# Output projection started inside the last RWKV pair on the tensor engine, with the shift-state transposes moved to other PSUM banks

A Trainium2 kernel in raw Bass, reviewed for correctness before it was run.

## The reference

~~~python
import jax, jax.numpy as jnp
from jax import lax
import numpy as np
D_MODEL = 2048
BATCH = 1
SEQ = 256
DEPTH = 1
DEC_BATCH = 8
DEC_SEQ = 8
PAST_LEN = 2048
PAGE_SIZE = 128
MIX_WIDTH = D_MODEL
POOL_WIDTH = MIX_WIDTH // 2
POOL_WINDOWS = (2, 4, 8, 16)
POOL_GROUP = POOL_WIDTH // len(POOL_WINDOWS)
POOL_BUF = max(POOL_WINDOWS) - 1
RWKV_WIDTH = MIX_WIDTH - POOL_WIDTH
HEAD_DIM = 64
N_HEADS = RWKV_WIDTH // HEAD_DIM
DECAY_LORA = 64
AAA_LORA = 64
GATE_LORA = 160
SHIFT_WIDTH = 3 * RWKV_WIDTH + DECAY_LORA + AAA_LORA + GATE_LORA
PROJ_WIDTH = POOL_WIDTH + SHIFT_WIDTH
LNX_EPS = 64e-5
RMS_EPS = 1e-6
N_EXPERTS = 16
N_EXPERT_GROUPS = 4
EXPERTS_PER_GROUP = N_EXPERTS // N_EXPERT_GROUPS
TOP_K = 2
GROUP_SCORE_K = 2
D_EXPERT = D_MODEL // 2
MOE_BLOCK = 128
kernel_name = "hybrid_pool_rwkv7_moe_adaln_step"
def _rmsnorm(x, g):
    xf = x.astype(jnp.float32)
    return xf * lax.rsqrt(jnp.mean(xf * xf, -1, keepdims=True) + RMS_EPS) * g.astype(jnp.float32)
def _ada_norm(x, g, shift, scale):
    h = _rmsnorm(x, g) * (1.0 + scale[:, None, :].astype(jnp.float32)) + shift[:, None, :].astype(jnp.float32)
    return h.astype(x.dtype)
def _pool_mixer(p, buf, pos0, w_pool, scale):
    B, L, _ = p.shape
    ext = jnp.concatenate([buf.astype(p.dtype), p], 1)
    cs = jnp.concatenate([jnp.zeros((B, 1, POOL_WIDTH), jnp.float32),
                          jnp.cumsum(ext.astype(jnp.float32), 1)], 1)
    end = cs[:, POOL_BUF + 1:]
    pos = pos0 + jnp.arange(L)
    pf = p.astype(jnp.float32)
    outs = []
    for gi, win in enumerate(POOL_WINDOWS):
        sl = slice(gi * POOL_GROUP, (gi + 1) * POOL_GROUP)
        s0 = POOL_BUF + 1 - win
        wsum = end[..., sl] - cs[:, s0:s0 + L, sl]
        cnt = jnp.minimum(pos + 1, win).astype(jnp.float32)[None, :, None]
        pooled = wsum / cnt - pf[..., sl]
        outs.append(jnp.einsum('blc,cd->bld', pooled, w_pool[gi].astype(jnp.float32)))
    y = jnp.concatenate(outs, -1) * scale.astype(jnp.float32)
    return y.astype(p.dtype), ext[:, -POOL_BUF:]
def _rwkv7(z, shift_prev, S0, mu, w0, w2, a0, a2, g2, k_k, k_a, r_k, lnx_w, lnx_b):
    B, L, _ = z.shape
    f32 = jnp.float32
    zf = z.astype(f32)
    zprev = jnp.concatenate([shift_prev.astype(f32)[:, None], zf[:, :-1]], 1)
    zs = zf + (zprev - zf) * mu.astype(f32)
    o = 3 * RWKV_WIDTH
    r = zs[..., :RWKV_WIDTH]
    k = zs[..., RWKV_WIDTH:2 * RWKV_WIDTH]
    v = zs[..., 2 * RWKV_WIDTH:o]
    wd = zs[..., o:o + DECAY_LORA]
    ad = zs[..., o + DECAY_LORA:o + DECAY_LORA + AAA_LORA]
    gd = zs[..., o + DECAY_LORA + AAA_LORA:]
    w = -jax.nn.softplus(-(w0.astype(f32) + jnp.tanh(wd) @ w2.astype(f32))) - 0.5
    a = jax.nn.sigmoid(a0.astype(f32) + ad @ a2.astype(f32))
    g = jax.nn.sigmoid(gd) @ g2.astype(f32)
    heads = lambda t: t.reshape(B, L, N_HEADS, HEAD_DIM)
    kk = heads(k * k_k.astype(f32))
    kk = kk / jnp.maximum(jnp.sqrt(jnp.sum(kk * kk, -1, keepdims=True)), 1e-12)
    k = k * (1.0 + (a - 1.0) * k_a.astype(f32))
    decay = jnp.exp(-jnp.exp(w))
    tm = lambda t: jnp.moveaxis(t, 1, 0)
    seqs = (tm(heads(r)), tm(heads(decay)), tm(heads(k)), tm(heads(v)), tm(-kk), tm(kk * heads(a)))
    def step(S, inp):
        rt, wt, kt, vt, at, bt = inp
        sa = jnp.einsum('bhij,bhj->bhi', S, at)
        S = S * wt[:, :, None, :] + sa[..., None] * bt[:, :, None, :] + vt[..., None] * kt[:, :, None, :]
        return S, jnp.einsum('bhij,bhj->bhi', S, rt)
    S_fin, ys = lax.scan(step, S0.astype(f32), seqs)
    y = jnp.moveaxis(ys, 0, 1)
    mean = jnp.mean(y, -1, keepdims=True)
    var = jnp.mean(jnp.square(y - mean), -1, keepdims=True)
    y = ((y - mean) * lax.rsqrt(var + LNX_EPS)).reshape(B, L, RWKV_WIDTH) * lnx_w.astype(f32) + lnx_b.astype(f32)
    bonus = jnp.sum(heads(r * k * r_k.astype(f32)), -1, keepdims=True) * heads(v)
    y = (y + bonus.reshape(B, L, RWKV_WIDTH)) * g
    return y.astype(z.dtype), S_fin, z[:, -1]
def _moe(h, w_router, b_router, w_gate, w_up, w_down):
    T, D = h.shape
    f32 = jnp.float32
    scores = jax.nn.sigmoid(jnp.einsum('td,de->te', h, w_router).astype(f32))
    sel = scores + b_router.astype(f32)
    gscore = jnp.sum(lax.top_k(sel.reshape(T, N_EXPERT_GROUPS, EXPERTS_PER_GROUP), GROUP_SCORE_K)[0], -1)
    gbest = jnp.argmax(gscore, -1)
    in_group = (jnp.arange(N_EXPERTS) // EXPERTS_PER_GROUP)[None, :] == gbest[:, None]
    _, idx = lax.top_k(jnp.where(in_group, sel, -jnp.inf), TOP_K)
    wts = jnp.take_along_axis(scores, idx, 1)
    wts = wts / jnp.sum(wts, -1, keepdims=True)
    A = T * TOP_K
    e_flat = idx.reshape(A)
    tok_flat = jnp.repeat(jnp.arange(T, dtype=jnp.int32), TOP_K)
    w_flat = wts.reshape(A)
    order = jnp.argsort(e_flat, stable=True)
    e_sorted = e_flat[order]
    counts = jnp.bincount(e_flat, length=N_EXPERTS)
    start = jnp.cumsum(counts) - counts
    padded = (counts + MOE_BLOCK - 1) // MOE_BLOCK * MOE_BLOCK
    pend = jnp.cumsum(padded)
    pstart = pend - padded
    dest = pstart[e_sorted] + (jnp.arange(A) - start[e_sorted])
    n_blocks = -(-(A + N_EXPERTS * (MOE_BLOCK - 1)) // MOE_BLOCK)
    R = n_blocks * MOE_BLOCK
    row_tok = jnp.zeros((R,), jnp.int32).at[dest].set(tok_flat[order])
    row_w = jnp.zeros((R,), f32).at[dest].set(w_flat[order])
    block_e = jnp.searchsorted(pend, jnp.arange(n_blocks) * MOE_BLOCK, side='right')
    block_e = jnp.minimum(block_e, N_EXPERTS - 1)
    def run_block(args):
        toks, e = args
        xb = h[toks]
        act = jax.nn.silu(xb @ w_gate[e]) * (xb @ w_up[e])
        return act @ w_down[e]
    yb = lax.map(run_block, (row_tok.reshape(n_blocks, MOE_BLOCK), block_e))
    y = yb.reshape(R, D) * row_w[:, None].astype(yb.dtype)
    return jnp.zeros_like(h).at[row_tok].add(y.astype(h.dtype))
def _trunk(x, c, st_wkv, st_pool, st_shift, pos0, prm):
    B, L, D = x.shape
    new_wkv, new_pool, new_shift = [], [], []
    for l in range(DEPTH):
        mod = jnp.einsum('bd,dk->bk', jax.nn.silu(c), prm['w_ada'][l]) + prm['b_ada'][l]
        sh_a, sc_a, gt_a, sh_m, sc_m, gt_m = jnp.split(mod, 6, axis=-1)
        h = _ada_norm(x, prm['norm1_g'][l], sh_a, sc_a)
        proj = jnp.einsum('bld,dp->blp', h, prm['w_in'][l])
        y_pool, buf = _pool_mixer(proj[..., :POOL_WIDTH], st_pool[l], pos0, prm['w_pool'][l], prm['pool_scale'][l])
        y_rwkv, S_fin, sh = _rwkv7(proj[..., POOL_WIDTH:], st_shift[l], st_wkv[l], prm['mu_shift'][l],
                                   prm['w0'][l], prm['w2'][l], prm['a0'][l], prm['a2'][l], prm['g2'][l],
                                   prm['k_k'][l], prm['k_a'][l], prm['r_k'][l], prm['lnx_w'][l], prm['lnx_b'][l])
        mix = jnp.einsum('blm,md->bld', jnp.concatenate([y_pool, y_rwkv], -1), prm['w_out'][l])
        x = x + (gt_a[:, None, :] * mix).astype(x.dtype)
        h2 = _ada_norm(x, prm['norm2_g'][l], sh_m, sc_m)
        ff = _moe(h2.reshape(B * L, D), prm['w_router'], prm['b_router'],
                  prm['w_gate'][l], prm['w_up'][l], prm['w_down'][l]).reshape(B, L, D)
        x = x + (gt_m[:, None, :] * ff).astype(x.dtype)
        new_wkv.append(S_fin.astype(x.dtype))
        new_pool.append(buf.astype(x.dtype))
        new_shift.append(sh.astype(x.dtype))
    y = _rmsnorm(x, prm['final_g']).astype(x.dtype)
    return y, jnp.stack(new_wkv), jnp.stack(new_pool), jnp.stack(new_shift)
def setup_inputs(seed: int = 0) -> dict:
    key = jax.random.key(seed)
    k = jax.random.split(key, 32)
    f32 = jnp.float32
    D = D_MODEL
    nrm = lambda kk, shape, s: jax.random.normal(kk, shape, f32) * s
    return {
        'x_prompt': nrm(k[0], (BATCH, SEQ, D), 1.0),
        'x_sample': nrm(k[1], (DEC_BATCH, DEC_SEQ, D), 1.0),
        'state_wkv': nrm(k[2], (DEPTH, DEC_BATCH, N_HEADS, HEAD_DIM, HEAD_DIM), 0.3),
        'state_pool': nrm(k[3], (DEPTH, DEC_BATCH, POOL_BUF, POOL_WIDTH), 1.0),
        'state_shift': nrm(k[4], (DEPTH, DEC_BATCH, SHIFT_WIDTH), 1.0),
        'c_prompt': nrm(k[5], (BATCH, D), 1.0),
        'c_sample': nrm(k[6], (DEC_BATCH, D), 1.0),
        'w_ada': nrm(k[7], (DEPTH, D, 6 * D), 0.5 * D ** -0.5),
        'b_ada': nrm(k[8], (DEPTH, 6 * D), 0.02),
        'norm1_g': 1.0 + nrm(k[9], (DEPTH, D), 0.02),
        'norm2_g': 1.0 + nrm(k[10], (DEPTH, D), 0.02),
        'w_in': nrm(k[11], (DEPTH, D, PROJ_WIDTH), D ** -0.5),
        'w_pool': nrm(k[12], (DEPTH, len(POOL_WINDOWS), POOL_GROUP, POOL_GROUP), POOL_GROUP ** -0.5),
        'pool_scale': 1.0 + nrm(k[13], (DEPTH, POOL_WIDTH), 0.1),
        'mu_shift': jax.random.uniform(k[14], (DEPTH, SHIFT_WIDTH), f32, 0.0, 1.0),
        'w0': jax.random.uniform(k[15], (DEPTH, RWKV_WIDTH), f32, -4.0, 0.0),
        'w2': nrm(k[16], (DEPTH, DECAY_LORA, RWKV_WIDTH), 0.1 * DECAY_LORA ** -0.5),
        'a0': nrm(k[17], (DEPTH, RWKV_WIDTH), 0.1),
        'a2': nrm(k[18], (DEPTH, AAA_LORA, RWKV_WIDTH), 0.1 * AAA_LORA ** -0.5),
        'g2': nrm(k[19], (DEPTH, GATE_LORA, RWKV_WIDTH), GATE_LORA ** -0.5),
        'k_k': 0.85 + nrm(k[20], (DEPTH, RWKV_WIDTH), 0.05),
        'k_a': 1.0 + nrm(k[21], (DEPTH, RWKV_WIDTH), 0.05),
        'r_k': nrm(k[22], (DEPTH, RWKV_WIDTH), 0.1),
        'lnx_w': 1.0 + nrm(k[23], (DEPTH, RWKV_WIDTH), 0.02),
        'lnx_b': nrm(k[24], (DEPTH, RWKV_WIDTH), 0.02),
        'w_out': nrm(k[25], (DEPTH, MIX_WIDTH, D), MIX_WIDTH ** -0.5),
        'w_router': nrm(k[26], (D, N_EXPERTS), D ** -0.5),
        'b_router': nrm(k[27], (N_EXPERTS,), 0.01),
        'w_gate': nrm(k[28], (DEPTH, N_EXPERTS, D, D_EXPERT), D ** -0.5),
        'w_up': nrm(k[29], (DEPTH, N_EXPERTS, D, D_EXPERT), D ** -0.5),
        'w_down': nrm(k[30], (DEPTH, N_EXPERTS, D_EXPERT, D), D_EXPERT ** -0.5),
        'final_g': 1.0 + nrm(k[31], (D,), 0.02),
    }
def reference(x_prompt, x_sample, state_wkv, state_pool, state_shift, c_prompt, c_sample,
              w_ada, b_ada, norm1_g, norm2_g, w_in, w_pool, pool_scale, mu_shift,
              w0, w2, a0, a2, g2, k_k, k_a, r_k, lnx_w, lnx_b, w_out,
              w_router, b_router, w_gate, w_up, w_down, final_g):
    prm = dict(w_ada=w_ada, b_ada=b_ada, norm1_g=norm1_g, norm2_g=norm2_g, w_in=w_in, w_pool=w_pool,
               pool_scale=pool_scale, mu_shift=mu_shift, w0=w0, w2=w2, a0=a0, a2=a2, g2=g2,
               k_k=k_k, k_a=k_a, r_k=r_k, lnx_w=lnx_w, lnx_b=lnx_b, w_out=w_out,
               w_router=w_router, b_router=b_router, w_gate=w_gate, w_up=w_up, w_down=w_down,
               final_g=final_g)
    B = x_prompt.shape[0]
    dt = x_prompt.dtype
    z_wkv = jnp.zeros((DEPTH, B, N_HEADS, HEAD_DIM, HEAD_DIM), dt)
    z_pool = jnp.zeros((DEPTH, B, POOL_BUF, POOL_WIDTH), dt)
    z_shift = jnp.zeros((DEPTH, B, SHIFT_WIDTH), dt)
    y_prompt, wkv_p, pool_p, shift_p = _trunk(x_prompt, c_prompt, z_wkv, z_pool, z_shift, 0, prm)
    y_sample, wkv_s, pool_s, shift_s = _trunk(x_sample, c_sample, state_wkv, state_pool, state_shift, PAST_LEN, prm)
    return (y_prompt, y_sample, wkv_p, pool_p, shift_p, wkv_s, pool_s, shift_s)
_drawn_inputs = setup_inputs
def setup_inputs(seed=0):
    import zlib
    import numpy as np
    out = dict(_drawn_inputs(seed))
    spreads = {}
    factors = {'w2': 3.873, 'lnx_w': 12.434, 'lnx_b': 13.619, 'final_g': 8.276, 'norm2_g': 3.215}
    for name, (base, spread) in spreads.items():
        noise = np.random.default_rng([zlib.crc32(name.encode()), seed]).standard_normal(out[name].shape)
        drawn = base * np.exp(spread * noise) if base else spread * noise
        out[name] = __import__('jax').numpy.asarray(drawn.astype(out[name].dtype))
    for name, factor in factors.items():
        out[name] = (out[name] * factor).astype(out[name].dtype)
    return out
~~~

## The kernel before

This version passed the check below.

Parts that the change does not touch are left out, as marked.

~~~python
from contextlib import ExitStack
import concourse.bass as bass
from concourse import mybir
from concourse.alu_op_type import AluOpType as ALU
ACT = mybir.ActivationFunctionType
AX = mybir.AxisListType
F32 = mybir.dt.float32
I32 = mybir.dt.int32
U32 = mybir.dt.uint32
P = 128
D = 2048
KT = D // P
NP_TOK, NB, NL = 256, 8, 8
T = NP_TOK + NB * NL
TILES = [(0, 128), (128, 128), (256, 64)]
NC9 = 1 + NB
WIN = (2, 4, 8, 16)
BUF = 15
PW = 1024
RW = 1024
HD = 64
PAIRS = RW // P
SH = 3 * RW + 64 + 64 + 160
PROJ = PW + SH
C = 64
NCH = T // C
EXT = BUF + NP_TOK
EXTS = BUF + NL
ZS = 1 + NL
ZW = 1 + NP_TOK + NB * ZS
NE, NG, EPG = 16, 4, 4
FE = 1024
FT = FE // P
UNIT = 4096
SLOT = 64
MAXB = NE + (2 * T - 1) // SLOT
RMS_EPS, LNX_EPS = 1e-6, 64e-5
DECAY = 0.6065306597126334
K_MU, K_W0, K_A0, K_KK, K_KA, K_RK, K_LW, K_LB = 0, 3, 4, 5, 6, 7, 8, 9
R_PS, R_G1, R_G2, R_MUT = 80, 88, 104, 120
NROW = 123
NADA = 6 * KT
SH_A, SC_A, GT_A, SH_M, SC_M, GT_M = (k * KT for k in range(6))
# ... lines 44 to 70 left out
def build(nc, A, O):
    ctx = ExitStack()
    with ctx:
        def sb(name, shape, dt=F32, scope=None):
            return (scope or ctx).enter_context(nc.sbuf_tensor(name, shape, dt))
        own = {}
        def sem(name, scope=None):
            handle = (scope or ctx).enter_context(nc.semaphore(name))
            own.setdefault(id(scope), []).append(handle)
            return handle
        PS = ctx.enter_context(nc.psum_tensor("PS", [P, 8, 512], F32))
        ident = sb("ident", [P, P])
        eps = sb("eps", [P, 2])
        PT = sb("PT", [P, P])
# ... lines 85 to 119 left out
def phase_a(nc, A, O, sb, sem, sc, G):
# ... lines 121 to 123 left out
    with ExitStack() as es:
# ... lines 125 to 145 left out
        def _(sp):
            sp.dma_start(crow[0:1, :], A["c_prompt"]).then_inc(ld_c, 16)
            sp.dma_start(crow[1:NC9, :], A["c_sample"]).then_inc(ld_c, 16)
            for u in range(2):
                sp.dma_start(abuf[:, u], w_ada[u, :, :, 0:512]).then_inc(ld_a[u], 16)
# ... lines 151 to 154 left out
            for name, at, r0, n in rows:
                sp.dma_start(prow[at:at + n, :], A[name][0, r0 * P:(r0 + n) * P].rearrange("(r c) -> r c", c=P)
                             ).then_inc(ld_p, 16)
            sp.dma_start(prow[R_MUT + 2:R_MUT + 3, 0:32], A["mu_shift"][0:1, 26 * P:SH]).then_inc(ld_p, 16)
            with sp.Fori(1, 8) as i:
                for u in range(2):
# ... lines 161 to 165 left out
        def _(act):
# ... lines 167 to 172 left out
            act.wait_ge(ld_c, 32)
            nc.scalar.activation(junk[0:NC9, :], crow[:, :], ACT.Sigmoid).then_inc(sil_a, 1)
            act.wait_ge(cs_ready, 1)
            for i, (t0, n) in enumerate(TILES):
# ... lines 177 to 251 left out
        def _(ve):
            o = Order(ve, ve_seq)
            nc.vector.memset(prow[:, :], 0.0).then_inc(prow_zero, 1)
            ve.wait_ge(sil_a, 1)
            nc.vector.tensor_tensor(crow[:, :], crow[:, :], junk[0:NC9, :], ALU.mult).then_inc(cs_ready, 1)
            ve.wait_ge(t_c, 1)
            o.did(nc.vector.memset(silT[:, :, :], 0.0))
# ... lines 259 to 338 left out
F_PREP, F_TOK, F_MM, F_LEVEL, F_G, F_U, F_ST, F_SCAN, F_END = 11, 3, 3, 1, 1, 1, 1, 4, 2
N_DVE, N_POOL = 41, 10
NPRE = 11
LEVELS = 5
def phase_b(nc, A, O, sb, sem, sc, G):
# ... lines 344 to 349 left out
    W = [PS[:, 4 + b, :] for b in range(4)]
    with ExitStack() as es:
# ... lines 352 to 354 left out
        EW = EXT + NB * EXTS
# ... lines 356 to 389 left out
        st, stl, pout = late[:, 1920:1984], late[:, 1984:2048], t("pout", [C, P])
        zlast = t("zlast", [P, 27, NC9])
        (k_iota, k_masks, k_zero, pre_mm, pre_ev, w_used, pool_in, pooled_ok, t_pool, t_pt, ptok_ok, ld_wp,
         ld_lora, ld_sraw, ld_a2) = s(
# ... lines 394 to 396 left out
        wu, h_ok, n_own, ln_ev, ssm_ok = s("wu0 wu1 wu2"), *s("h_ok n_own ln_ev ssm_ok")
        (t_s0, s0_ev, l_q, l_a, l_g, lev, z_ev, z_done, pc_ok, t_ss, sq_ok, ss_ev, t_bs, rk_ok, bs_ev, bk_ok, bk2_ok,
         ra_ok, t_tok, tok_ev, t_mm, mm_ev, mm2_ev, abd_ok, rst, t_z, z_cp, t_e, t_t, inv_ok, bd_ok, a_half,
         a_cp, a_turn, a_red, t_sg, sg_ev, t_g, g_ev, t_u, u_ev, u_ev2, t_st, st_ok, t_y, uvx_ok, t_sf, sf_ok, t_so,
         so_ev, yt_ev, t_mn, yc_ok, t_vr, vr_ev, fin, cs_ok, cse_ok, e_ok, k2_ok, out_w, a_own, v_own, p_own, t_sh,
         sh_ev, out_p, mix_ev, ptok_ev, ext_ok, ext_used, lzs_ok, lora_ok) = s(
            "t_s0 s0_ev l_q l_a l_g lev z_ev z_done pc_ok t_ss sq_ok ss_ev t_bs rk_ok bs_ev bk_ok bk2_ok "
            "ra_ok t_tok tok_ev t_mm mm_ev mm2_ev abd_ok rst t_z z_cp t_e t_t inv_ok bd_ok a_half "
            "a_cp a_turn a_red t_sg sg_ev t_g g_ev t_u u_ev u_ev2 t_st st_ok t_y uvx_ok t_sf sf_ok t_so "
            "so_ev yt_ev t_mn yc_ok t_vr vr_ev fin cs_ok cse_ok e_ok k2_ok out_w a_own v_own p_own t_sh "
            "sh_ev out_p mix_ev ptok_ev ext_ok ext_used lzs_ok lora_ok")
        shrow = abuf[0:NC9].rearrange("p u k n -> p (u k n)")
        state_in = A["state_wkv"][0].rearrange("b h i j -> (h i) b j")
        state_out = O["wkv_s"][0].rearrange("(q b) h i j -> b i q h j", b=2)
        prompt_out = O["wkv_p"][0, 0].rearrange("h i j -> i h j")
        RKV = [PW + j * RW for j in range(3)]
        LORA = PW + 3 * RW
        pre_cols = [(k * P, P) for k in range(8)] + [(LORA, P), (LORA + P, P), (LORA + 2 * P, 32)]
        WBASE = [16 * len(range(j, NPRE, 3)) for j in range(3)]
        UBASE = [len(range(j, NPRE, 3)) for j in range(3)]
# ... lines 417 to 419 left out
        def mix_out(act, g):
            act.wait_ge(t_pool, g + 1)
            for m_ in range(2):
                m = nc.scalar.activation(catT[:, 2 * g + m_, :], W[m_][:, 0:T], ACT.Copy,
                                         scale=PT[:, R_PS + 2 * g + m_:R_PS + 2 * g + m_ + 1])
            m.then_inc(mix_ev, 1)
# ... lines 426 to 458 left out
        def _(sp):
# ... lines 460 to 464 left out
                sp.wait_ge(wu[q % 3], q // 3)
                sp.dma_start(wbuf[:, q % 3, :, 0:n], w_in[:, :, c0:c0 + n]).then_inc(ld_w[q % 3], 16)
            for j in range(3):
                sp.wait_ge(wu[j], UBASE[j])
                sp.dma_start(wbuf[:, j], w_in[:, :, RKV[j]:RKV[j] + P]).then_inc(ld_w[j], 16)
            with sp.Fori(0, PAIRS - 1) as i:
                for j in range(3):
                    sp.wait_ge(wu[j], UBASE[j] + 1 + i)
                    sp.dma_start(wbuf[:, j], w_in[:, :, bass.ds(RKV[j] + (i + 1) * P, P)]).then_inc(ld_w[j], 16)
                for ch in range(2):
                    for u in range(2):
                        sp.wait_ge(a_half, 4 * i + 2 * ch + u + 1)
                        sp.dma_start(abuf[:, u], w_ada[u, :, :, bass.ds((2 * i + ch + 9) * 512, 512)]
                                     ).then_inc(ld_a2[u], 16)
            for u in range(2):
                sp.wait_ge(a_half, 4 * (PAIRS - 1) + u + 1)
                sp.dma_start(abuf[:, u], w_ada[u, :, :, 23 * 512:24 * 512]).then_inc(ld_a2[u], 16)
            for j in range(4):
                if j < 3:
                    sp.wait_ge(wu[j], UBASE[j] + PAIRS)
                sp.dma_start(G["wo"][:, j], G["w_out"][:, :, j * P:(j + 1) * P]).then_inc(G["s_wo"][j], 16)
            sp.wait_ge(sh_ev, 1)
            for dst, r0, nr in (("shift_p", 0, 1), ("shift_s", 1, NB)):
                sp.dma_start(O[dst][0], shrow[r0:r0 + nr, 0:SH]).then_inc(shift_out, 16)
        @block.gpsimd
        def _(pool):
            for t_, n in ((mrow, 0), (mcol, 1)):
                for h in range(2):
                    nc.gpsimd.iota(t_[64 * h:64 * h + 64, :], pattern=[[0, 2], [n, C]], base=0,
                                   channel_multiplier=1 - n).then_inc(k_iota, 1)
            for h in range(2):
                nc.gpsimd.iota(bmask_i[64 * h:64 * h + 64, :], pattern=[[-8, NB]], base=0,
                               channel_multiplier=1).then_inc(k_iota, 1)
            pool.wait_ge(k_iota, 6)
            for x_ in (ext, rmask, ra, abd, invt, uv, vp, z3, lz, g2b, lg2, w2a2, zlast):
                nc.gpsimd.memset(x_ if x_ is ext else x_[:], 1.0 if x_ is rmask else 0.0).then_inc(p_own, 1)
            pool.wait_ge(p_own, 13)
            for r in half:
                nc.gpsimd.tensor_copy(ident2[r, :], ident[r, r]).then_inc(p_own, 1)
                pool.wait_ge(p_own, 14 + (r is half[1]))
            nc.gpsimd.memset(rmask[:, 0:NP_TOK:C], 0.0)
            nc.gpsimd.memset(rmask[:, NP_TOK:T:NL], 0.0)
            for g, w in enumerate(WIN):
# ... lines 508 to 518 left out
            for hf in range(2):
# ... lines 520 to 523 left out
                pool.sem_inc(ptok_ok, 1)
            def pair(i, last):
                o = Order(pool, p_own, 15 + i * N_POOL)
                earlier(pool, t_y, i)
# ... lines 528 to 537 left out
                pool.wait_ge(cs_ok, i + 1)
                earlier(pool, fin, i)
                nc.gpsimd.tensor_tensor(cse[:, :], cs[:, :], sg[:, :], ALU.subtract).then_inc(cse_ok, 1)
                pool.wait_ge(lev, 3 * i + 2)
                pool.sem_inc(past_pool, 1)
                o.did(nc.gpsimd.tensor_scalar(ka[:, :], aa[:, :], pc[:, K_KA:K_KA + 1], pomk[:, 0:1], ALU.mult, ALU.add))
                o.settle()
                pool.wait_ge(z_done, i + 1)
                nc.gpsimd.tensor_tensor(k2[:, :], zk[:, :], ka[:, :], ALU.mult).then_inc(k2_ok, 1)
                pool.wait_ge(k2_ok, i + 1)
# ... lines 548 to 552 left out
                pool.sem_inc(bk2_ok, 1)
                if not last:
                    n = i + 1
                    pool.wait_ge(l_g, i + 1)
# ... lines 557 to 573 left out
                    for h in range(2):
                        pool.dma_start(state_out[b, :, :, at(2 * i + h), :], so[C * b:C * b + C, :, h:h + 1, :]
                                       ).then_inc(out_w, 16)
                pool.dma_start(prompt_out[:, at(2 * i, 2), :],
                               pout[:, :].rearrange("p (h j) -> p h j", h=2)).then_inc(out_w, 16)
                assert o.n == N_POOL, o.n
            pair(0, False)
            with pool.Fori(1, PAIRS - 1) as i:
                pair(i, False)
            pair(PAIRS - 1, True)
            pool.wait_ge(out_w, 16 * 5 * PAIRS)
            pool.wait_ge(out_p, 16 * 5)
        @block.tensor
        def _(pe):
            def project(j, k, i):
                if k == 0:
                    pe.wait_ge(ld_w[j], WBASE[j] + 16 * (i + 2))
                    pe.wait_ge(z_done, i + 1)
                m = nc.tensor.matmul(PS[:, j, 0:T], wbuf[:, j, k, :], hT[:, k, :], start=(k == 0), stop=(k == KT - 1))
                if k == KT - 1:
                    m.then_inc(wu[j], 1)
            def pool_mix(g):
                pe.wait_ge(pooled_ok, g + 1)
                pe.wait_ge(ld_wp, 16)
                for m_ in range(2):
                    for k in range(2):
                        m = nc.tensor.matmul(W[m_][:, 0:T], wp[:, g, k, m_ * P:(m_ + 1) * P], pooled[:, k, :],
                                             start=(k == 0), stop=(k == 1))
                m.then_inc(t_pool, 1)
            for q in range(NPRE):
                c0, n = pre_cols[q]
                pe.wait_ge(ld_w[q % 3], 16 * (q // 3 + 1))
                if q >= 4:
                    pe.wait_ge(pre_ev, q - 3)
                for k in range(KT):
                    if q == 0 and k % 4 == 0:
                        pe.wait_ge(h_ok, k // 4 + 1)
                    m = nc.tensor.matmul(PS[0:n, q % 4, 0:T], wbuf[:, q % 3, k, 0:n], hT[:, k, :],
                                         start=(k == 0), stop=(k == KT - 1))
                m.then_inc(wu[q % 3], 1)
                if 1 <= q <= 8:
                    pe.wait_ge(pool_in, q)
                    if q == 5:
# ... lines 617 to 620 left out
                    if q > 2:
                        pe.wait_ge(mix_ev, q // 2 - 1)
                    pool_mix(q // 2 - 1)
            pe.wait_ge(ptok_ok, 2)
            pe.wait_ge(mix_ev, 4)
            pe.wait_ge(lora_ok, 1)
            for j in range(3):
                pe.wait_ge(ld_w[j], WBASE[j] + 16)
                pe.wait_ge(pre_ev, NPRE)
                for k in range(KT):
                    m = nc.tensor.matmul(PS[:, j, 0:T], wbuf[:, j, k, :], hT[:, k, :], start=(k == 0), stop=(k == KT - 1))
                m.then_inc(wu[j], 1)
            def ada(i, ch, u):
                pe.wait_ge(ld_a2[u], 16 * (2 * i + ch + 1))
                if u == 0:
                    earlier(pe, a_red, 2 * i + ch)
                ada_half(nc, PS[:, 3, :], silT, abuf, u).then_inc(a_half, 1)
            def turn(i, ch):
                pe.wait_ge(a_cp, 2 * i + ch + 1)
                ada_turn(nc, PS[:, 3, :], asum, ident).then_inc(a_turn, 1)
            def pair(i, last):
                units = iter([] if last else [(j, k) for j in (1, 0, 2) for k in range(KT)])
                def fill(n):
                    for _, (j, k) in zip(range(n), units):
                        project(j, k, i)
                earlier(pe, yc_ok, i)
                earlier(pe, so_ev, i, 2)
                pe.wait_ge(ld_sraw, 16 * i + 16)
                for q in range(4):
                    m = nc.tensor.transpose(W[0][:, q * P:(q + 1) * P], sraw[:, 2 * q:2 * q + 2, :], ident[:, :])
                m.then_inc(t_s0, 1)
                pe.wait_ge(ld_lora, 64 * i + 64)
                nc.tensor.matmul(W[1][:, 0:T], w2a2[:, 0, :], lwa[:, :], start=True, stop=True).then_inc(l_q, 1)
                nc.tensor.matmul(W[2][:, 0:T], w2a2[:, 1, :], lwa[:, :], start=True, stop=True).then_inc(l_a, 1)
                earlier(pe, ln_ev, i, 2)
                nc.tensor.matmul(W[3][:, 0:T], g2a[:, :], lg1[:, :], start=True, stop=False)
                nc.tensor.matmul(W[3][:, 0:T], g2b[:, :], lg2[:, :], start=False, stop=True).then_inc(l_g, 1)
                ada(i, 0, 0)
                pe.wait_ge(sq_ok, i + 1)
                pe.wait_ge(s0_ev, i + 1)
                nc.tensor.matmul(W[0][:, 0:T], onesb[:, :], tb[:, :], start=True, stop=True).then_inc(t_ss, 1)
                ada(i, 0, 1)
                fill(F_PREP)
                pe.wait_ge(rk_ok, i + 1)
                pe.wait_ge(lev, 3 * i + 1)
                nc.tensor.matmul(W[1][:, 0:T], onesb[:, :], rk[:, :], start=True, stop=True).then_inc(t_bs, 1)
                pe.wait_ge(z_done, i + 1)
                pe.wait_ge(ssm_ok, i + 1)
                pe.wait_ge(lev, 3 * i + 3)
                for c in range(NCH):
                    dst = W[0][:, c * P:(c + 1) * P] if c < 4 else W[3][:, P:2 * P]
                    nc.tensor.transpose(dst, vp[:, c * C:c * C + P], ident[:, :])
                pe.wait_ge(bk_ok, i + 1)
                pe.wait_ge(bk2_ok, i + 1)
                for c in range(NCH):
                    dst = W[2][:, c * P:(c + 1) * P] if c < 4 else W[3][:, 0:P]
                    m = nc.tensor.transpose(dst, bk[:, c].rearrange("p x t -> p (x t)"), ident[:, :])
                m.then_inc(t_tok, 1)
# ... lines 679 to 687 left out
                def each(bank, left, right, start, stop):
                    for c in range(NCH):
                        for h, r in enumerate(half):
                            m = nc.tensor.matmul(W[bank][r, c * C:(c + 1) * C], left(c, h), right(c, h),
                                                 start=(start and c == 0), stop=(stop and c == NCH - 1),
                                                 skip_group_check=True)
                    return m
# ... lines 695 to 701 left out
                for n in range(1, LEVELS + 1):
                    pe.wait_ge(inv_ok, 6 * i + n)
                    if n == 1:
                        pe.wait_ge(abd_ok, i + 1)
                    else:
                        pe.wait_ge(mm_ev, i + 1)
                        turned()
                    each(3, lambda c, h: abd[:, c, h, :], lambda c, h: inv[:, c, :], True, True).then_inc(t_z, 1)
                    if n == 1:
                        fill(F_LEVEL)
                    elif n == 2:
                        turn(i, 0)
                    elif n <= 4:
                        ada(i, 1, n - 3)
                    pe.wait_ge(z_cp, 5 * i + n)
# ... lines 717 to 728 left out
                m.then_inc(t_sg, 1)
                each(2, lambda c, h: mm[:, c, h, 1, :], lambda c, h: uv[:, c, half[h]], True, False)
                pe.wait_ge(sg_ev, i + 1)
                for h, r in enumerate(half):
                    m = nc.tensor.matmul(W[2][r, 4 * C:5 * C], sgy[:, 1, :], ident[:, r], start=False, stop=False,
                                         skip_group_check=True)
                m.then_inc(t_g, 1)
                for h, r in enumerate(half):
                    nc.tensor.matmul(W[3][r, 4 * C:5 * C], ident[:, r], sgy[:, 0, :], start=True, stop=False,
                                     skip_group_check=True)
                turn(i, 1)
                pe.wait_ge(bd_ok, 6 * i + 6)
                for c in range(4):
                    now = (0, 4) if c == 0 else (c,)
                    if c:
                        pe.wait_ge(st_ok, 4 * i + c)
                        for h, r in enumerate(half):
                            m = nc.tensor.matmul(W[2][r, c * C:(c + 1) * C], ra[:, c, h, 1, :], st[:, :], start=False,
                                                 stop=(c == 3), skip_group_check=True)
                        m.then_inc(t_g, 1)
                        for h, r in enumerate(half):
                            nc.tensor.matmul(W[3][r, c * C:(c + 1) * C], st[:, :], ra[:, c, h, 0, :], start=False,
                                             stop=False, skip_group_check=True)
                    fill(F_G)
                    pe.wait_ge(g_ev, 4 * i + c + 1)
                    for x_ in now:
                        for h, r in enumerate(half):
                            m = nc.tensor.matmul(W[0][r, x_ * C:(x_ + 1) * C], invt[:, x_, h, :], gs_[:, x_, :],
                                                 start=(c == 0 and x_ == 0), stop=(c == 3), skip_group_check=True)
                    m.then_inc(t_u, 1)
                    fill(F_U)
# ... lines 760 to 765 left out
                    for x_ in now:
                        for h, r in enumerate(half):
                            m = nc.tensor.matmul(W[3][r, x_ * C:(x_ + 1) * C], uv[:, x_, r], mm[:, x_, h, 0, :],
                                                 start=False, stop=(c == 3), skip_group_check=True)
                    if c < 3:
                        fill(F_ST)
# ... lines 772 to 780 left out
                pe.wait_ge(sf_ok, i + 1)
                pe.sem_inc(past_pe, 1)
                nc.tensor.transpose(W[2][0:C, 0:P], st[:, :], ident[:, :])
                for q in range(4):
                    m = nc.tensor.transpose(W[1][:, q * P:(q + 1) * P], sfin[:, 2 * q:2 * q + 2, :], ident[:, :])
                m.then_inc(t_so, 1)
                fill(F_END)
                pe.wait_ge(yt_ev, i + 1)
                nc.tensor.matmul(W[0][:, 0:T], onesd[:, :], yw[:, :], start=True, stop=True).then_inc(t_mn, 1)
                fill(KT * 3)
                pe.wait_ge(yc_ok, i + 1)
                nc.tensor.matmul(W[3][:, 0:T], onesd[:, :], tb[:, :], start=True, stop=True).then_inc(t_vr, 1)
            pair(0, False)
            with pe.Fori(1, PAIRS - 1) as i:
                pair(i, False)
            pair(PAIRS - 1, True)
            pe.wait_ge(yc_ok, PAIRS)
            pe.wait_ge(so_ev, 2 * PAIRS)
            pe.wait_ge(a_red, 2 * PAIRS)
            pe.wait_ge(z_done, PAIRS)
            for j in range(27):
                n = min(P, SH - j * P)
                m = nc.tensor.transpose(PS[0:NC9, j // 4, (j % 4) * P:(j % 4) * P + n], zlast[0:n, j, :],
                                        ident[0:n, 0:n])
            m.then_inc(t_sh, 1)
        @block.scalar
        def _(act):
            act.wait_ge(k_zero, 1)
            for q in range(8):
                act.wait_ge(wu[q % 3], q // 3 + 1)
                act.wait_ge(ext_used, q)
                nc.scalar.copy(ext_prompt(ext), PS[:, q % 4, 0:NP_TOK])
                nc.scalar.copy(ext_sample(ext, 0, BUF), spT[:, q, :].rearrange("p (b l) -> p b l", l=BUF))
                nc.scalar.copy(ext_sample(ext), PS[:, q % 4, NP_TOK:T].rearrange("p (b l) -> p b l", l=NL)
                               ).then_inc(ext_ok, 1)
                act.wait_ge(t_pt, q)
                nc.scalar.copy(plast[:, :], PS[:, q % 4, T - P:T]).then_inc(pool_in, 1)
                act.wait_ge(pool_in, q + 1)
                act.sem_inc(pre_ev, 1)
                if q == 4:
                    nc.scalar.copy(ptok[:, :], W[2]).then_inc(ptok_ev, 1)
                if q in (3, 5, 7):
                    mix_out(act, q // 2 - 1)
            act.wait_ge(t_pt, 8)
# ... lines 825 to 831 left out
            nc.scalar.activation(lg2[0:32, :], lg2[0:32, :], ACT.Sigmoid).then_inc(lora_ok, 1)
            def pair(i, last):
                for j in (1, 0, 2):
                    act.wait_ge(wu[j], UBASE[j] + 1 + i)
# ... lines 836 to 858 left out
                act.wait_ge(l_g, i + 1)
                earlier(act, fin, i)
                nc.scalar.copy(gg[:, :], W[3][:, 0:T]).then_inc(lev, 1)
                act.wait_ge(cse_ok, i + 1)
# ... lines 863 to 870 left out
                def a_copy(ch):
                    act.wait_ge(a_half, 4 * i + 2 * ch + 2)
                    if ch == 0:
                        earlier(act, a_turn, i, 2)
                    else:
                        act.wait_ge(a_turn, 2 * i + 1)
                    nc.scalar.copy(asum[:, :], PS[:, 3, :]).then_inc(a_cp, 1)
# ... lines 878 to 884 left out
                for c in range(4):
                    now = slice(0, 5, 4) if c == 0 else slice(c, c + 1)
                    act.wait_ge(t_g, 4 * i + c + 1)
                    nc.scalar.copy(gs_[:, now, :], cut(W[2][:, 0:T])[:, now, :]).then_inc(g_ev, 1)
                    act.wait_ge(t_u, 4 * i + c + 1)
                    nc.scalar.copy(uv[half[1], now, half[1]], cut(W[0][:, 0:T])[half[1], now, :]).then_inc(u_ev2, 1)
                act.wait_ge(t_y, i + 1)
                nc.scalar.copy(yw[:, :], W[3][:, 0:T]).then_inc(yt_ev, 1)
                act.wait_ge(t_so, i + 1)
                earlier(act, out_w, i, 80)
                nc.scalar.copy(pout[:, :], W[2][0:C, 0:P]).then_inc(so_ev, 1)
                nc.scalar.copy(sout[:, :, :].rearrange("p b j -> p (b j)"), W[1]).then_inc(so_ev, 1)
                act.wait_ge(t_vr, i + 1)
                nc.scalar.activation(cse[:, :], W[3][:, 0:T], ACT.Ln, bias=eps[:, 1:2]).then_inc(ln_ev, 1)
                act.wait_ge(ln_ev, 2 * i + 2)
                nc.scalar.activation(cse[:, :], cse[:, :], ACT.Exp, scale=-0.5).then_inc(vr_ev, 1)
            pair(0, False)
            with act.Fori(1, PAIRS - 1) as i:
                pair(i, False)
            pair(PAIRS - 1, True)
            act.wait_ge(t_sh, 1)
            nc.scalar.copy(shrow[:, 0:27 * P], PS[0:NC9, 0:7, :].rearrange("p b n -> p (b n)")[:, 0:27 * P]
                           ).then_inc(sh_ev, 1)
        @block.vector
        def _(ve):
            o = Order(ve, v_own)
            modulate(nc, ve, o, hT, G["gs"], adaT[:, SH_A:SH_A + KT, :], done=h_ok)
            masks(ve, o)
            ve.wait_ge(k_zero, 1)
            for q in range(8):
                g, w = q // 2, WIN[q // 2]
                ve.wait_ge(ext_ok, q + 1)
                src = ext
                for n in range(g + 1):
                    dst, lo, d = (sa, sb_)[n % 2], 2 ** (n + 1) - 1, 2 ** n
                    o.did(nc.vector.tensor_tensor(dst[:, lo:EW], src[:, lo:EW], src[:, lo - d:EW - d], ALU.add))
                    o.settle()
                    src = dst
                if g >= 1:
                    ve.wait_ge(t_pool, g)
                o.did(nc.vector.tensor_tensor(pooled[:, q % 2, 0:NP_TOK], ext_prompt(src), rc[:, g, :], ALU.mult))
                o.settle()
                o.did(nc.vector.tensor_tensor(pooled[:, q % 2, 0:NP_TOK], pooled[:, q % 2, 0:NP_TOK], ext_prompt(ext),
# ... lines 928 to 935 left out
            for r, (q, n, dst) in enumerate(((8, P, lwa), (9, P, lg1), (10, 32, lg2))):
# ... lines 937 to 941 left out
                o.did(nc.vector.tensor_copy(cur[:, :, 0], sprevT[0:n, 24 + r, :]))
                o.did(nc.vector.tensor_copy(zlast[0:n, 24 + r, :], bank[:, NP_TOK - 1:T:NL]))
                o.settle()
                o.did(nc.vector.tensor_tensor(lzd[0:n, 0:NP_TOK], lz[0:n, 0:NP_TOK], lz[0:n, 1:1 + NP_TOK], ALU.subtract))
# ... lines 946 to 954 left out
            base = o.n
            def pair(i, last):
                o = Order(ve, v_own, base + i * N_DVE)
                o.did(nc.vector.tensor_copy(pc[:, :].unsqueeze(2), PT[:, 0:80].rearrange("p (k q) -> p k q", q=8)[:, :, at(i)]))
# ... lines 959 to 990 left out
                for j in range(3):
                    o.did(nc.vector.tensor_copy(zlast[:, at(i + 8 * j), :], z3[:, j, NP_TOK:ZW:ZS].unsqueeze(1)))
                o.settle()
                ve.sem_inc(z_done, 1)
                ve.wait_ge(lev, 3 * i + 1)
                nc.vector.tensor_tensor_scan(cs[:, :], rmask[:, :], sg[:, :], 0.0, ALU.mult, ALU.add).then_inc(cs_ok, 1)
                ve.wait_ge(t_ss, i + 1)
                nc.vector.tensor_scalar(rn[:, :], W[0][:, 0:T], 1e-24, None, ALU.max).then_inc(ssm_ok, 1)
                if not isinstance(i, int) or i:
                    norm(i - 1)
                ve.wait_ge(k2_ok, i + 1)
# ... lines 1002 to 1096 left out
            def norm(i):
# ... lines 1098 to 1106 left out
                nc.vector.tensor_tensor(catT[:, at(i + 8), :], yw[:, :].unsqueeze(1), gg[:, :].unsqueeze(1), ALU.mult
                                        ).then_inc(fin, 1)
            def ada_store(i, ch, o, last):
                ve.wait_ge(a_turn, 2 * i + ch + 1)
                o.did(nc.vector.tensor_reduce(a4[:, :, :], ada_parts(PS[:, 3, :]), AX.X, ALU.add))
# ... lines 1112 to 1114 left out
                o.did(nc.vector.tensor_tensor(adaT[:, rows, :], a4[:, :, :],
                                              bT[:, rows].unsqueeze(2).broadcast_to([P, 4, NC9]), ALU.add))
            pair(0, False)
            with ve.Fori(1, PAIRS - 1) as i:
                pair(i, False)
            pair(PAIRS - 1, True)
            norm(PAIRS - 1)
def phase_mix(nc, A, O, sb, sem, G):
    PS, ident, eps, PT, adaT, catT, ring, wo, w_out, s_wo, past_pe, past_pool, ld_w = (
        G[k] for k in "PS ident eps PT adaT catT ring wo w_out s_wo past_pe past_pool ld_w".split())
    x2 = sb("x2", [P, 3, D])
    h2 = sb("h2", [P, 3, D])
# ... lines 1127 to 1134 left out
    ssq = sb("ssq", [P, 8])
    cat = catT[:, :, :].rearrange("p k t -> p (k t)")
    gtm = cat[:, 0:2 * D].rearrange("p (v n) -> p v n", v=2)
    ysb = cat[:, 2 * D:2 * D + 1024].rearrange("p (q n) -> p q n", q=2)
# ... lines 1139 to 1153 left out
    def load_unit(eng, e, u):
        src = (w_gate, w_up)[u % 2][at(e), u // 2] if u < 8 else w_down[at(e), u - 8]
        src = src.rearrange("e p k n -> p (e k) n")
        eng.dma_start(unit(u, src.shape[2]), src).then_inc(ld_e[u % 6], 16)
# ... lines 1158 to 1166 left out
    hot = mt("hot", [P, 2, P])
    gs2 = mt("gs2", [P, KT, NC9])
    wrt = mt("wrt", [P, KT, 32])
    r4 = mt("r4", [P, 8, 12])
# ... lines 1171 to 1183 left out
    GB = (7, 0, 1, 2, 3)
    with nc.Block() as block:
        @block.sync
        def _(sp):
            for i, (t0, n) in enumerate(TILES):
                src = A["x_prompt"][0, t0:t0 + n] if i < 2 else A["x_sample"].rearrange("b l d -> (b l) d")
                sp.dma_start(x2[0:n, i, :], src).then_inc(s_x, 16)
            sp.dma_start(browt[:, :], A["b_router"].partition_broadcast(P)).then_inc(s_br, 16)
# ... lines 1192 to 1195 left out
            for g in range(1, 4):
                for j in range(4):
                    sp.wait_ge(u_wo, 4 * g - 3 + j)
                    sp.dma_start(wo[:, j], w_out[:, :, g * 512 + j * P:g * 512 + (j + 1) * P]).then_inc(s_wo[j], 16)
                load_unit(sp, 0, g)
            for u in (4, 5):
# ... lines 1202 to 1217 left out
            pool.sem_inc(p_own, 1)
            own(nc.gpsimd.affine_select(out=tri[:, :], in_=ones[:, :], compare_op=ALU.is_gt, fill=0.0, base=0,
                                        pattern=[[1, P]], channel_multiplier=-1))
            own(nc.gpsimd.iota(slot_i[:, :], pattern=[[1, SLOT]], base=0, channel_multiplier=0))
            own(nc.gpsimd.iota(bnum_i[:, :], pattern=[[1, 32]], base=0, channel_multiplier=0))
            own(nc.gpsimd.tensor_copy(slotf[:, :], slot_i[:, :]))
            own(nc.gpsimd.tensor_copy(slotw[:, :], slot_i[:, :]))
            own(nc.gpsimd.tensor_copy(bnum[:, :], bnum_i[:, :]))
            own(nc.gpsimd.memset(hot[:, :, :], 0.0))
            own(nc.gpsimd.memset(hot[0:1, 0, :], 1.0))
            own(nc.gpsimd.affine_select(out=hot[:, 1, 0:C], in_=ones[:, 0:C], compare_op=ALU.is_ge, fill=0.0, base=8,
                                        pattern=[[1, C]], channel_multiplier=-8))
            own(nc.gpsimd.affine_select(out=hot[:, 1, 0:C], in_=hot[:, 1, 0:C], compare_op=ALU.is_ge, fill=0.0, base=-1,
                                        pattern=[[-1, C]], channel_multiplier=8))
            pool.sem_inc(p_own, 1)
        @block.tensor
        def _(pe):
            def product(g, j):
                pe.wait_ge(s_wo[j], 16 * g + 16)
                if not isinstance(g, int):
                    pe.wait_ge(gated, 4 * g - 3 + j)
                for k in range(KT):
                    m = nc.tensor.matmul(PS[:, j, 0:T], wo[:, j, k, :], catT[:, k, :], start=(k == 0),
                                         stop=(k == KT - 1))
                m.then_inc(u_wo, 1)
            def back(g):
                pe.wait_ge(gated, 4 * g + 4)
                pe.wait_ge(x2_ok, g + 1)
                for j in range(4):
                    for i, (t0, n) in enumerate(TILES):
                        m = nc.tensor.transpose(PS[0:n, 4 + i, j * P:(j + 1) * P], gated_tile[:, j, t0:t0 + n],
                                                ident[:, :])
                m.then_inc(t_back, 1)
            for k in range(KT):
                m = nc.tensor.transpose(PS[0:NC9, 4 + k // 4, (k % 4) * P:(k % 4 + 1) * P], adaT[:, GT_M + k, :],
                                        ident[:, :])
            m.then_inc(t_gt, 1)
            for j in range(4):
                product(0, j)
            pe.wait_ge(gt_ev, 1)
            with pe.Fori(1, 4) as g:
                product(g, 0)
                back(g - 1)
# ... lines 1261 to 1301 left out
            for i in range(3):
                for i2 in range(i + 1):
                    nc.tensor.matmul(PS[:, 7, i * NE:(i + 1) * NE], tri[:, :] if i2 == i else ones[:, :],
                                     chosen[:, i2, :], start=(i2 == 0), stop=(i2 == i))
            for i in range(3):
# ... lines 1307 to 1309 left out
        def _(act):
            act.wait_ge(t_gt, 1)
            act.wait_ge(p_own, 1)
            nc.scalar.copy(gtr[0:NC9, :], PS[0:NC9, 4:8, :].rearrange("p c n -> p (c n)")).then_inc(gt_ev, 1)
            for g in range(4):
                act.wait_ge(x2_ok, g + 2)
# ... lines 1316 to 1346 left out
        def _(ve):
# ... lines 1348 to 1352 left out
            def gate(g):
                for j in range(4):
# ... lines 1355 to 1358 left out
                    nc.vector.tensor_tensor(
                        gated_tile[:, j, NP_TOK:T].rearrange("p (b l) -> p b l", l=NL),
                        PS[:, j, NP_TOK:T].rearrange("p (b l) -> p b l", l=NL),
                        adaT[:, at(GT_A + 4 * g + j), 1:NC9].rearrange("p a b -> p (a b)").unsqueeze(2)
                        .broadcast_to([P, NB, NL]), ALU.mult).then_inc(gated, 1)
            def add(g):
# ... lines 1365 to 1477 left out
    with ExitStack() as es:
# ... lines 1479 to 1491 left out
        NBK = len(back)
# ... lines 1493 to 1731 left out
INPUTS = ["x_prompt", "x_sample", "state_wkv", "state_pool", "state_shift", "c_prompt", "c_sample", "w_ada", "b_ada",
          "norm1_g", "norm2_g", "w_in", "w_pool", "pool_scale", "mu_shift", "w0", "w2", "a0", "a2", "g2", "k_k", "k_a",
          "r_k", "lnx_w", "lnx_b", "w_out", "w_router", "b_router", "w_gate", "w_up", "w_down", "final_g"]
OUTPUTS = [("y_prompt", (1, NP_TOK, D)), ("y_sample", (NB, NL, D)), ("wkv_p", (1, 1, RW // HD, HD, HD)),
           ("pool_p", (1, 1, BUF, PW)), ("shift_p", (1, 1, SH)), ("wkv_s", (1, NB, RW // HD, HD, HD)),
           ("pool_s", (1, NB, BUF, PW)), ("shift_s", (1, NB, SH))]
def kernel(**inputs):
# ... lines 1739 to 1743 left out
    A = {n: nc.dram_tensor(f"in_{n}", arrays[f"in_{n}"].shape, F32, kind="ExternalInput").ap() for n in INPUTS}
    O = {n: nc.dram_tensor(f"out_{n}", shape, F32, kind="ExternalOutput").ap() for n, shape in OUTPUTS}
# ... lines 1746 to 1749 left out
~~~

## The change

In the last head pair the tensor engine has no next pair to project, so its filler slots stand empty. The change fills them with the first 15 of 16 contraction steps of output-projection columns 0 to 2. These accumulate in PSUM banks 0 to 2, and `product(0, j)` in the mix phase adds only the final step. The shift-state transposes therefore leave banks 0 to 2 and go through banks 3 to 7 in two rounds, 20 blocks and then 7, with a handshake on `t_sh` and `sh_ev`.

~~~diff
--- before.py
+++ after.py
@@ -482,9 +482,9 @@
             for j in range(4):
                 if j < 3:
                     sp.wait_ge(wu[j], UBASE[j] + PAIRS)
                 sp.dma_start(G["wo"][:, j], G["w_out"][:, :, j * P:(j + 1) * P]).then_inc(G["s_wo"][j], 16)
-            sp.wait_ge(sh_ev, 1)
+            sp.wait_ge(sh_ev, 2)
             for dst, r0, nr in (("shift_p", 0, 1), ("shift_s", 1, NB)):
                 sp.dma_start(O[dst][0], shrow[r0:r0 + nr, 0:SH]).then_inc(shift_out, 16)
         @block.gpsimd
         def _(pool):
@@ -591,8 +591,15 @@
                     pe.wait_ge(z_done, i + 1)
                 m = nc.tensor.matmul(PS[:, j, 0:T], wbuf[:, j, k, :], hT[:, k, :], start=(k == 0), stop=(k == KT - 1))
                 if k == KT - 1:
                     m.then_inc(wu[j], 1)
+            def mixed(j, k, i):
+                if k == 0:
+                    pe.wait_ge(G["s_wo"][j], 16)
+                    pe.wait_ge(z_done, i + 1)
+                elif k == KT - 2 and j == 0:
+                    pe.wait_ge(fin, i)
+                nc.tensor.matmul(PS[:, j, 0:T], G["wo"][:, j, k, :], catT[:, k, :], start=(k == 0), stop=False)
             def pool_mix(g):
                 pe.wait_ge(pooled_ok, g + 1)
                 pe.wait_ge(ld_wp, 16)
                 for m_ in range(2):
@@ -638,12 +645,16 @@
             def turn(i, ch):
                 pe.wait_ge(a_cp, 2 * i + ch + 1)
                 ada_turn(nc, PS[:, 3, :], asum, ident).then_inc(a_turn, 1)
             def pair(i, last):
-                units = iter([] if last else [(j, k) for j in (1, 0, 2) for k in range(KT)])
+                units = iter([(j, k) for k in range(KT - 1) for j in range(3)] if last else
+                             [(j, k) for j in (1, 0, 2) for k in range(KT)])
                 def fill(n):
                     for _, (j, k) in zip(range(n), units):
-                        project(j, k, i)
+                        if last:
+                            mixed(j, k, i)
+                        else:
+                            project(j, k, i)
                 earlier(pe, yc_ok, i)
                 earlier(pe, so_ev, i, 2)
                 pe.wait_ge(ld_sraw, 16 * i + 16)
                 for q in range(4):
@@ -798,10 +809,13 @@
             pe.wait_ge(so_ev, 2 * PAIRS)
             pe.wait_ge(a_red, 2 * PAIRS)
             pe.wait_ge(z_done, PAIRS)
             for j in range(27):
-                n = min(P, SH - j * P)
-                m = nc.tensor.transpose(PS[0:NC9, j // 4, (j % 4) * P:(j % 4) * P + n], zlast[0:n, j, :],
+                n, r = min(P, SH - j * P), j % 20
+                if j == 20:
+                    m.then_inc(t_sh, 1)
+                    pe.wait_ge(sh_ev, 1)
+                m = nc.tensor.transpose(PS[0:NC9, 3 + r // 4, (r % 4) * P:(r % 4) * P + n], zlast[0:n, j, :],
                                         ident[0:n, 0:n])
             m.then_inc(t_sh, 1)
         @block.scalar
         def _(act):
@@ -902,9 +916,11 @@
             with act.Fori(1, PAIRS - 1) as i:
                 pair(i, False)
             pair(PAIRS - 1, True)
             act.wait_ge(t_sh, 1)
-            nc.scalar.copy(shrow[:, 0:27 * P], PS[0:NC9, 0:7, :].rearrange("p b n -> p (b n)")[:, 0:27 * P]
+            nc.scalar.copy(shrow[:, 0:20 * P], PS[0:NC9, 3:8, :].rearrange("p b n -> p (b n)")).then_inc(sh_ev, 1)
+            act.wait_ge(t_sh, 2)
+            nc.scalar.copy(shrow[:, 20 * P:27 * P], PS[0:NC9, 3:5, :].rearrange("p b n -> p (b n)")[:, 0:7 * P]
                            ).then_inc(sh_ev, 1)
         @block.vector
         def _(ve):
             o = Order(ve, v_own)
@@ -1235,9 +1251,9 @@
             def product(g, j):
                 pe.wait_ge(s_wo[j], 16 * g + 16)
                 if not isinstance(g, int):
                     pe.wait_ge(gated, 4 * g - 3 + j)
-                for k in range(KT):
+                for k in range(KT - 1 if g == 0 and j < 3 else 0, KT) if isinstance(g, int) else range(KT):
                     m = nc.tensor.matmul(PS[:, j, 0:T], wo[:, j, k, :], catT[:, k, :], start=(k == 0),
                                          stop=(k == KT - 1))
                 m.then_inc(u_wo, 1)
             def back(g):
~~~

## The check

The check is the build for the chip, then a run in the instruction-level simulator with its race detector on. The run must end, and the outputs must be finite and agree with the reference within bounds. The ways it can end:

A. it passes
B. a data race: two accesses to the same memory (SBUF, PSUM or DRAM) that nothing orders, a PSUM bank conflict among them
C. a semaphore race: a wait that different increments can meet, or an increment or clear that is not ordered with a wait and can change what the wait sees
D. deadlock or hang: instructions wait on each other for ever, whether the build finds the cycle, the simulator stops, or the run times out
E. NaN or inf turns up in an output or on the way
F. wrong values: finite, but they differ from the reference by more than the check allows
G. a read of memory that was never written or still holds another tile's data, or an access out of bounds
H. the build refuses the kernel: no space, an operand or instruction that the hardware rules do not allow, or a check of the builder such as low-precision accumulation
I. the chip stops the program with an error

## The review, before the run

**Filler units.** With `last`, `units` holds 15 × 3 = 45 entries, k-major. `fill(KT * 3)` drains whatever is left before the `t_vr` matmul. Each bank gets `start` at k=0 and `stop=False` throughout. `product(0, j)` for j<3 then runs only k=15, with `start=False, stop=True`. No other write to banks 0 to 2 is visible in between, because the gate transposes use banks 4 to 7. The accumulation is sound and keeps the old k order.

**Banks 0 to 2 at entry.** `mixed` waits for `z_done` ≥ 8 at k=0 for each j. `project` uses the same guard before overwriting a bank that ACT has read.

**Weights.** `pe.wait_ge(G["s_wo"][j], 16)` can be met only by the first load of each slot, since the next load waits on `u_wo` in the mix phase. SP issues these loads after `a_half` ≥ 29 and ≥ 30. PE produces both before `fill(F_PREP)`, so there is no cycle. The `wu[j]` target `UBASE[j] + PAIRS` is reached by the initial projection plus seven pairs.

**catT.** Rows 0 to 7 are covered by `pe.wait_ge(mix_ev, 4)`. `F_PREP` = 11 units reach only k=3. Before any later fill PE waits for `lev` ≥ 3·7+3. ACT's third `lev` increment follows `earlier(act, fin, i)`, so `fin` ≥ 7 already holds, which covers rows 8 to 14. The explicit `fin` wait at k=14 agrees. Row 15 is read only in the next phase.

**Shift handshake.** The 20 blocks fill 5 × 512 columns exactly, and `t_sh` becomes 1 on block 19. ACT copies banks 3 to 7 and raises `sh_ev` to 1. PE waits for that, writes blocks 20 to 26 in banks 3 and 4, and raises `t_sh` to 2. SP now waits for 2. Block 26 writes 32 columns; the copied tail beyond them holds round-one data and is not stored, because the store stops at `SH` = 3360.

**Banks 3 to 7 at the transposes.** The old code used `j // 4`, which is banks 0 to 6. The new index `3 + r // 4` reaches bank 7 for j = 16 to 19. The waits in front are unchanged:
- Bank 3 is covered by `a_red` ≥ 16.
- Bank 4, the mean in `W[0]`, is covered by `yc_ok` ≥ 8.
- Banks 5 and 6 are covered by `so_ev` ≥ 16.
- Bank 7 is `W[3]`. PE's last instruction in pair 7 writes the variance there and raises `t_vr`. ACT then runs `nc.scalar.activation(cse[:, :], W[3][:, 0:T], ACT.Ln, ...).then_inc(ln_ev, 1)`.

That Ln raises `ln_ev` to 16. PE waits on `ln_ev` only through `earlier(pe, ln_ev, i, 2)`, whose last value is 14.

None of the four waits implies the Ln. `yc_ok` precedes `t_vr` on PE itself. Both `so_ev` increments come before the Ln in ACT's stream. `a_red` and `z_done` come from the vector engine's pair body, and the `vr_ev` result of pair 7 is consumed only in `norm(PAIRS - 1)`, which follows it.

PE can therefore write `PS[0:9, 7, 0:512]` while ACT reads `PS[0:128, 7, 0:320]`. Partitions 0 to 8 and columns 0 to 319 overlap, so these are the same bytes. The Trainium skill's PSUM page says that a TensorE write and a ScalarE read in one bank and quadrant must be kept apart by a semaphore. The 16 transposes before bank 7 give the Ln a head start, so the values may well come out right, but a head start is not an order. The missing line is a wait for `ln_ev` ≥ 2 * PAIRS.

Least trust: the bank-7 transposes after the last pair.

A 10%, B 81%, C 2%, D 2%, E 1%, F 2%, G 1%, H 1%, I 0%.

Forecast: B

## The result

The version failed with a data race.

~~~text
PsumBankConflict: PSUM bank conflict (core 0): Activation READ(PS) and the earlier PE WRITE(PS) both use PSUM bank 7, partitions 0-31, and nothing orders them: the earlier instruction is PE instruction #3142 and engine Activation is only synchronized with PE instructions through #3122. Two engines may not access one 2048-byte PSUM bank within the same 32-partition quadrant at the same time, reads included and whether or not their bytes overlap (here partitions 0-8 on PE and 0-127 on Activation): the bank is one single-ported RAM per partition and the hardware does not arbitrate. On trn2 the NEFF runs to completion and NRT reports TRAINIUM_NC_ERROR_TYPE_PSUM_COLLISION (NRT_EXEC_COMPLETED_WITH_ERR, code 1004), a colliding read can return corrupted data and a colliding Activation or DVE write is mostly dropped; measured for every pairing of a PE write, an Activation read or write and a DVE read or write in one block, clean across quadrants and across banks. Order the two with a semaphore wait, or put them on different banks. (neuron-cc's scheduler fences such pairs, in a pass concourse does not run; Tile serializes the accesses to each PSUM bank.)
Prior Instruction I-2512 :  PE Matmult out=[dt.float32@PS_set+3968:[[4096, 9], [1, 128]]] in=[dt.float32@ident_set:[[128, 128], [1, 128]], dt.float32@zlast_set+171:[[243, 128], [1, 9]]] start_tensor_calc=True stop_tensor_calc=True is_transpose=True tile_size=(128, 32) tile_position=(0, 0)  update:S[t_sh]++1
Current Instruction I-2900 : ACT Activation wait:S[t_vr]>=8 out=[dt.float32@cse_set:[[320, 128], [1, 320]]] in=[dt.float32@PS_set+3584:[[4096, 128], [1, 320]], dt.float32@eps_set+1:[[2, 128], [1, 1]], 1, 0] func=ActivationFunctionType.Ln  update:S[ln_ev]++1
~~~

## The repair

A later version passed the same check. Against the failing version:

~~~diff
--- before.py
+++ after.py
@@ -804,20 +804,20 @@
             pair(0, False)
             with pe.Fori(1, PAIRS - 1) as i:
                 pair(i, False)
             pair(PAIRS - 1, True)
             pe.wait_ge(yc_ok, PAIRS)
             pe.wait_ge(so_ev, 2 * PAIRS)
             pe.wait_ge(a_red, 2 * PAIRS)
             pe.wait_ge(z_done, PAIRS)
             for j in range(27):
-                n, r = min(P, SH - j * P), j % 20
-                if j == 20:
+                n, r = min(P, SH - j * P), j % 16
+                if j == 16:
                     m.then_inc(t_sh, 1)
                     pe.wait_ge(sh_ev, 1)
                 m = nc.tensor.transpose(PS[0:NC9, 3 + r // 4, (r % 4) * P:(r % 4) * P + n], zlast[0:n, j, :],
                                         ident[0:n, 0:n])
             m.then_inc(t_sh, 1)
         @block.scalar
         def _(act):
             act.wait_ge(k_zero, 1)
             for q in range(8):
@@ -911,21 +911,21 @@
                 act.wait_ge(t_vr, i + 1)
                 nc.scalar.activation(cse[:, :], W[3][:, 0:T], ACT.Ln, bias=eps[:, 1:2]).then_inc(ln_ev, 1)
                 act.wait_ge(ln_ev, 2 * i + 2)
                 nc.scalar.activation(cse[:, :], cse[:, :], ACT.Exp, scale=-0.5).then_inc(vr_ev, 1)
             pair(0, False)
             with act.Fori(1, PAIRS - 1) as i:
                 pair(i, False)
             pair(PAIRS - 1, True)
             act.wait_ge(t_sh, 1)
-            nc.scalar.copy(shrow[:, 0:20 * P], PS[0:NC9, 3:8, :].rearrange("p b n -> p (b n)")).then_inc(sh_ev, 1)
+            nc.scalar.copy(shrow[:, 0:16 * P], PS[0:NC9, 3:7, :].rearrange("p b n -> p (b n)")).then_inc(sh_ev, 1)
             act.wait_ge(t_sh, 2)
-            nc.scalar.copy(shrow[:, 20 * P:27 * P], PS[0:NC9, 3:5, :].rearrange("p b n -> p (b n)")[:, 0:7 * P]
+            nc.scalar.copy(shrow[:, 16 * P:27 * P], PS[0:NC9, 3:6, :].rearrange("p b n -> p (b n)")[:, 0:11 * P]
                            ).then_inc(sh_ev, 1)
         @block.vector
         def _(ve):
             o = Order(ve, v_own)
             modulate(nc, ve, o, hT, G["gs"], adaT[:, SH_A:SH_A + KT, :], done=h_ok)
             masks(ve, o)
             ve.wait_ge(k_zero, 1)
             for q in range(8):
                 g, w = q // 2, WIN[q // 2]
~~~

## Which parts matter

Each of these was run through the same check:

- only the part of the repair at lines 813 to 814 (from `n, r = min(P, SH - j * P), j % 20`) of the failing version: read memory that it had not written, or went out of bounds ("RuntimeError: Attempt to read data for psum tensor PS (id: 1) accessed memory that's partially uninitialized")
- only the part of the repair at lines 920 to 922 (from `nc.scalar.copy(shrow[:, 0:20 * P], PS[0:NC9, 3:8, :].rearrange("p b n `) of the failing version: failed with a data race, as before

## Why

**The fault.** The new transpose line places blocks with `PS[0:NC9, 3 + r // 4, ...]` and `r = j % 20`. For j = 16 to 19 the bank is 3 + 4 = 7. The old index `j // 4` reached at most 26 // 4 = 6, so this code never used bank 7 before.

Bank 7 is `W[3]`, because `W = [PS[:, 4 + b, :] for b in range(4)]`. PE's last instruction in the last pair writes the variance there and increments `t_vr`. ACT answers with `nc.scalar.activation(cse[:, :], W[3][:, 0:T], ACT.Ln, bias=eps[:, 1:2]).then_inc(ln_ev, 1)`.

PE goes straight from the `t_vr` matmul to four waits: `yc_ok`, `so_ev`, `a_red` and `z_done`. None of them depends on that Ln. PE produced the variance only after seeing `yc_ok`. Both `so_ev` increments stand before the Ln in ACT's stream. In the printed code PE waits on `ln_ev` only through `earlier(pe, ln_ev, i, 2)`, inside the pair body.

**How the message comes about.** The PE write is at `PS_set+3968`, which is 7 × 512 + 384, and its input is `zlast_set+171`, which is 19 × 9. That is j = 19, the block that carries `t_sh`.

The ACT instruction is the Ln with `wait:S[t_vr]>=8`, so it belongs to pair 7. It is "only synchronized with PE instructions through #3122" and the write is #3142. The gap of 20 fits #3122 being the `t_vr` matmul and #3123 to #3142 being blocks 0 to 19.

Block 19 fills columns 384 to 511 of the bank and the Ln reads columns 0 to 319, so this reported pair shares no byte. The bank and quadrant are enough for the rule. Blocks 16 to 18 do overlap the bytes that the Ln reads, in partitions 0 to 8.

**The repair.** `r = j % 16` with `if j == 16` keeps round one in banks 3 to 6 and puts round two, blocks 16 to 26, in banks 3 to 5. The transposes no longer write bank 7, so the unordered pair is gone. This is a cure and not a silenced check.

The two ACT copies are changed to follow the layout. Round one is 16 × 128 = 2048 columns, exactly four banks. Round two is 11 × 128 = 1408 columns of three banks. They do not remove the race: with only them, the run failed with the data race as before.

They are still needed. With only the PE lines, ACT still copies `PS[0:NC9, 3:8, :]`, and the run stopped on a partially uninitialised read of `PS`. The probable place is bank 7 beyond column 319, because the printed uses of `W[3]` stay within columns 0 to 319. The message does not name the columns.

The repair leaves the `mixed` units, the shortened `product` and `sp.wait_ge(sh_ev, 2)` as they were, and the repaired version passed. They are not part of this fault.

**Not settled.** A `pe.wait_ge(ln_ev, 2 * PAIRS)` before block 16 should also order the two, since ACT itself waits for `ln_ev` at `2 * i + 2` right after this Ln; not run. Whether the failing version would also have given wrong numbers is not shown, because the detector stopped it first.

## On a chip

It could do harm on a chip too: the Trainium skill's PSUM page says that a TensorE write meeting a ScalarE read in one bank and quadrant raises a collision error (status 1004) and that the read mostly returns wrong data. By the code, blocks 16 to 18 also overwrite part of the variance in partitions 0 to 8 if they land before the Ln has read it. How the two would fall in time on a chip is not shown.

## The review in hindsight

The review was right in cause and letter. The deciding step was to list the new banks one at a time and ask which wait in front of the loop covers each. Banks 3 to 6 each found one. For bank 7 it named the last reader and stated that "None of the four waits implies the Ln." It also checked the last value that PE ever waits for on `ln_ev`, 14, against the 16 that this Ln produces.

One aside was not borne out in the simulator's order. It said the 16 transposes before bank 7 "give the Ln a head start, so the values may well come out right", though it rightly added that "a head start is not an order". The tool lists block 19 as the earlier instruction and the Ln as the current one, so in the simulator's order the head start did not hold.

It also argued from shared bytes. That is true for blocks 16 to 18, but the pair reported is disjoint in columns, and bank and quadrant alone decide, a rule that the review named in its next sentence. The cure it proposed, a wait on `ln_ev`, is not the one taken and has not been run.

## What to carry to other kernels

When a change moves work to other PSUM banks, the waits in front of it may guard only the old banks. For each new bank, name the last instruction on each other engine that touches it and find a wait that cannot be met before that instruction has completed. Do not settle for disjoint columns: two engines in one bank and quadrant need an order even when no byte is shared. When a layout changes on the writer, change the reader's ranges with it, since here the writer's half alone led to an uninitialised read.
